# A change to a kernel

A Trainium2 kernel in Tile. Each change is traced through the code before it is run; then its result is given, and at the end why.

## The inputs

From the reference program:

~~~python
D_MODEL = 1024
BATCH = 1
SEQ = 512
DEPTH = 2
CTX_LEN = 256
GRID_W = 64
HEAD_DIM = 64
N_Q_HEADS = 8
N_KV_HEADS = 2
Q_PER_KV = N_Q_HEADS // N_KV_HEADS
ATTN_WIDTH = N_Q_HEADS * HEAD_DIM
KV_WIDTH = N_KV_HEADS * HEAD_DIM
WINDOW = 128
Q_BLOCK = 128
ROPE_BASE = 10000.0
ROPE_PAIRS_PER_AXIS = HEAD_DIM // 4
CONV_WIDTH = 256
CONV_K = 3
SSM_WIDTH = 256
SSM_GROUP = 16
SSM_GROUPS = SSM_WIDTH // SSM_GROUP
SSM_STATE = 64
MIX_WIDTH = ATTN_WIDTH + CONV_WIDTH + SSM_WIDTH
IN_WIDTH = ATTN_WIDTH + 2 * KV_WIDTH + 3 * CONV_WIDTH + SSM_WIDTH
D_FF = 4 * D_MODEL
N_MOD = 6
EPS = 1e-6
NEG_INF = -1e30
kernel_name = 'hybrid_dit_parallel_groups'
_drawn_inputs = setup_inputs
def setup_inputs(seed: int = 0) -> dict:
    key = jax.random.key(seed)
    ks = jax.random.split(key, 24)
    f32 = jnp.float32
    nrm = lambda k, shape, s: jax.random.normal(k, shape, f32) * s
    lam_im_base = jnp.pi * jnp.arange(SSM_STATE, dtype=f32)
    return {
        'x': nrm(ks[0], (BATCH, SEQ, D_MODEL), 1.0),
        'c': nrm(ks[1], (BATCH, D_MODEL), 1.0),
        'ctx': nrm(ks[2], (BATCH, CTX_LEN, D_MODEL), 1.0),
        'c_ctx': nrm(ks[3], (D_MODEL,), 1.0),
        'w_ada': nrm(ks[4], (DEPTH, D_MODEL, N_MOD * D_MODEL), 0.5 * D_MODEL ** -0.5),
        'b_ada': nrm(ks[5], (DEPTH, N_MOD * D_MODEL), 0.02),
        'norm_g': 1.0 + nrm(ks[6], (DEPTH, 4, D_MODEL), 0.02),
        'w_in': nrm(ks[7], (DEPTH, D_MODEL, IN_WIDTH), D_MODEL ** -0.5),
        'conv_w': nrm(ks[8], (DEPTH, CONV_K, CONV_WIDTH), CONV_K ** -0.5),
        'attn_sink': nrm(ks[9], (DEPTH, N_Q_HEADS), 0.5),
        'ssm_lam_re': -0.5 + nrm(ks[10], (DEPTH, 2, SSM_GROUPS, SSM_STATE), 0.01),
        'ssm_lam_im': lam_im_base + nrm(ks[11], (DEPTH, 2, SSM_GROUPS, SSM_STATE), 0.01),
        'ssm_log_dt': jax.random.uniform(ks[12], (DEPTH, 2, SSM_GROUPS), f32,
                                         minval=math.log(1e-3), maxval=math.log(1e-1)),
        'ssm_b_re': nrm(ks[13], (DEPTH, 2, SSM_GROUPS, SSM_STATE, SSM_GROUP), (2 * SSM_GROUP) ** -0.5),
        'ssm_b_im': nrm(ks[14], (DEPTH, 2, SSM_GROUPS, SSM_STATE, SSM_GROUP), (2 * SSM_GROUP) ** -0.5),
        'ssm_c_re': nrm(ks[15], (DEPTH, 2, SSM_GROUPS, SSM_GROUP, SSM_STATE), (2 * SSM_STATE) ** -0.5),
        'ssm_c_im': nrm(ks[16], (DEPTH, 2, SSM_GROUPS, SSM_GROUP, SSM_STATE), (2 * SSM_STATE) ** -0.5),
        'ssm_d': nrm(ks[17], (DEPTH, SSM_WIDTH), 1.0),
        'w_glu': nrm(ks[18], (DEPTH, SSM_WIDTH, SSM_WIDTH), SSM_WIDTH ** -0.5),
        'b_glu': nrm(ks[19], (DEPTH, SSM_WIDTH), 0.02),
        'w_out': nrm(ks[20], (DEPTH, MIX_WIDTH, D_MODEL), MIX_WIDTH ** -0.5),
        'w_mlp_in': nrm(ks[21], (DEPTH, D_MODEL, D_FF), D_MODEL ** -0.5),
        'w_mlp_out': nrm(ks[22], (DEPTH, D_FF, D_MODEL), D_FF ** -0.5),
    }
def setup_inputs(seed=0):
    import zlib
    import numpy as np
    out = dict(_drawn_inputs(seed))
    spreads = {}
    factors = {'norm_g': 2.816,
     'attn_sink': 64.0,
     'ssm_lam_re': 64.0,
     'ssm_lam_im': 34.744,
     'ssm_log_dt': 39.72,
     'ssm_b_re': 50.28,
     'ssm_b_im': 48.576,
     'ssm_c_re': 50.552,
     'ssm_c_im': 49.072,
     'b_glu': 64.0}
    for name, (base, spread) in spreads.items():
        noise = np.random.default_rng([zlib.crc32(name.encode()), seed]).standard_normal(out[name].shape)
        drawn = base * np.exp(spread * noise) if base else spread * noise
        out[name] = __import__('jax').numpy.asarray(drawn.astype(out[name].dtype))
    for name, factor in factors.items():
        out[name] = (out[name] * factor).astype(out[name].dtype)
    return out
~~~

## The kernel

This version passes the check below. Parts that the changes do not touch are left out, as marked.

~~~python
import numpy as np
from contextlib import ExitStack
import concourse.bass as bass
import concourse.tile as tile
from concourse import mybir
F32 = mybir.dt.float32
F32R = mybir.dt.float32r
BF16 = mybir.dt.bfloat16
I32 = mybir.dt.int32
AF = mybir.ActivationFunctionType
OP = mybir.AluOpType
AX = mybir.AxisListType
P = 128
D = 1024
NL = 512
NCX = 256
NT = NL + NCX
NEG = -1e30
MAGIC = 12582912.0
TS = 8
NCH = NT // TS
CCH = NCX // TS
LCH = NL // TS
def consts():
# ... lines 25 to 31 left out
    ar, ac = row[:, None] * fr, col[:, None] * fr
# ... lines 33 to 70 left out
def bc(ap, axis, n):
    return ap.unsqueeze(axis).to_broadcast(list(ap.shape[:axis]) + [n] + list(ap.shape[axis:]))
def ssm_params(E, a):
    nc, tc = E.nc, E.tc
    V, G = nc.vector, nc.gpsimd
    cst = E.cst
    E.pw = cst.tile([P, 2, 32, 9], F32, name="ssm_pw")
    E.fz = cst.tile([P, 2, 32], F32, name="ssm_fz")
    E.w8 = cst.tile([P, 2, 32], F32, name="ssm_w8")
    E.r8 = cst.tile([P, 32], F32, name="ssm_r8")
    with tc.tile_pool(name="prm", bufs=1) as pool:
        cnt = [0]
        eng = [V]
# ... lines 84 to 101 left out
        def mul(x, y, o=None):
            return tt(x, y, OP.mult, o)
        def add(x, y, o=None):
# ... lines 105 to 115 left out
        def pow2(kf):
            b = ts(kf, 127.0, OP.add)
# ... lines 118 to 122 left out
        def exp(x):
            x = ts(x, 126.0, OP.min, -126.0, OP.max)
            kf = rnd(x, 1.4426950408889634)
            r = stt(kf, -0.693359375, x, OP.mult, OP.add)
            r = stt(kf, 2.12194440e-4, r, OP.mult, OP.add)
            q = horner(r, [1 / 5040, 1 / 720, 1 / 120, 1 / 24, 1 / 6, 0.5, 1.0])
            p = ts(q, 1.0, OP.add)
            k1 = rnd(kf, 0.5)
            k2 = sub(kf, k1)
            return mul(mul(p, pow2(k1)), pow2(k2))
        def sincos(t):
            n = rnd(t, 0.6366197723675814)
            r = t
            rest = np.pi / 2
            for k in range(5):
# ... lines 138 to 140 left out
                r = stt(n, -float(part), r, OP.mult, OP.add)
            z = mul(r, r)
            q = ts(z, -1.9515295891e-4, OP.mult, 8.3321608736e-3, OP.add)
            q = mul(q, z)
            q = stt(q, -1.6666654611e-1, z, OP.add, OP.mult)
            s = stt(q, 1.0, r, OP.add, OP.mult)
            q = ts(z, 2.443315711809948e-5, OP.mult, -1.388731625493765e-3, OP.add)
            q = mul(q, z)
            q = stt(q, 4.166664568298827e-2, z, OP.add, OP.mult)
            q = stt(q, -0.5, z, OP.add, OP.mult)
            c = ts(q, 1.0, OP.add)
            ni = new(I32)
            V.tensor_copy(ni, n)
            n1 = ts(n, 1.0, OP.add)
# ... lines 155 to 163 left out
            even = ts(odd, -1.0, OP.mult, 1.0, OP.add)
            ss = ts(bit(ni, 2), -1.0, OP.mult, 1.0, OP.add)
            cs_ = ts(bit(n1i, 2), -1.0, OP.mult, 1.0, OP.add)
            so = mul(add(mul(s, even), mul(c, odd)), ss)
            co = mul(add(mul(c, even), mul(s, odd)), cs_)
            return so, co
        def cmul(ar, ai, br, bi, o_r, o_i, shape):
            t1, t2, t3, t4 = (new(shape=shape) for _ in range(4))
            mul(ar, br, t1)
            mul(ai, bi, t2)
            mul(ar, bi, t3)
            mul(ai, br, t4)
            sub(t1, t2, o_r)
            add(t3, t4, o_i)
        lp = new(shape=(P, 96))
        nc.sync.dma_start(lp, a["ssm_prm"])
        lr, li, ld = lp[:, 0:32], lp[:, 32:64], lp[:, 64:96]
# ... lines 181 to 195 stand in the diff
        pw = E.pw
        V.memset(pw[:, 0, :, 0], 1.0)
        V.memset(pw[:, 1, :, 0], 0.0)
        mul(r, cs, pw[:, 0, :, 1])
        mul(r, sn, pw[:, 1, :, 1])
        for m in (1, 2, 4):
            def bcst(ap):
                return ap if m == 1 else bc(ap, 2, m)
            src = (lambda q: pw[:, q, :, 1:1 + m]) if m > 1 else (lambda q: pw[:, q, :, 1])
# ... lines 205 to 211 stand in the diff
        mul(cr, den, E.fz[:, 0])
        mul(ci, den, E.fz[:, 1])
        r2 = mul(r, r)
        r4 = mul(r2, r2)
        mul(r4, r4, E.r8)
        ur, ui = cs, sn
        for k in range(3):
            o_r, o_i = (E.w8[:, 0], E.w8[:, 1]) if k == 2 else (new(), new())
            cmul(ur, ui, ur, ui, o_r, o_i, (P, 32))
            ur, ui = o_r, o_i
def ssm_load(E, a, l):
    nc = E.nc
    S = Env()
    S.b = E.mp.tile([P, 2, 16, 16], F32, name="ssm_b", tag="T3", bufs=2)
    S.bb = E.mp.tile([P, 2, 16, 16], F32, name="ssm_bb", tag="ssm_bb", bufs=1)
    S.c = E.mp.tile([P, 2, 2, P], F32, name="ssm_c", tag="ssm_c", bufs=1)
    nc.sync.dma_start(S.b, a["ssm_b"][l])
    nc.sync.dma_start(S.c, a["ssm_c"][l])
    nc.vector.tensor_scalar(out=S.c[:, 1], in0=S.c[:, 1], scalar1=-1.0, scalar2=None, op0=OP.mult)
    lc = slice(l * 16, l * 16 + 16)
    fr, fi = bc(E.fz[:, 0, lc], 2, 16), bc(E.fz[:, 1, lc], 2, 16)
    t1 = E.mp.tile([P, 16, 16], F32, name="ssm_t", tag="ssm_y", bufs=2)
    t2 = E.mp.tile([P, 16, 16], F32, name="ssm_t", tag="ssm_y", bufs=2)
    V = nc.vector
    V.tensor_mul(t1, S.b[:, 0], fr)
    V.tensor_mul(t2, S.b[:, 1], fi)
    V.tensor_sub(S.bb[:, 0], t1, t2)
    t1 = E.mp.tile([P, 16, 16], F32, name="ssm_t", tag="ssm_y", bufs=2)
    t2 = E.mp.tile([P, 16, 16], F32, name="ssm_t", tag="ssm_y", bufs=2)
    V.tensor_mul(t1, S.b[:, 1], fr)
    V.tensor_mul(t2, S.b[:, 0], fi)
    V.tensor_add(S.bb[:, 1], t1, t2)
    S.dd = E.mp.tile([16, 16, 16], F32, name="ssm_dd", tag="ssm_dd", bufs=1)
    dv = a["ssm_d"][l].rearrange("(o g i) -> o g i", o=1, g=16)
# ... lines 246 to 282 stand in the diff
    U = {}
    cb = E.mp.tile([P, 2, 2, 4, 2, 16], F32, name="ssm_cb", tag="ssm_cb", bufs=1)
    G.memset(cb, 0.0)
# ... lines 286 to 292 stand in the diff
        c0 = (l * 2 + d) * 8 + half * 4
        b0 = d * 8 + half * 4
        cs = slice(c0, c0 + 4)
        bs = slice(b0, b0 + 4)
        u.cs = cs
        x = E.xa([P, 2, 4, 8, 16])
# ... lines 299 to 314 stand in the diff
            pt = E.pt(E.ps)
            for k in range(4):
                nc.tensor.transpose(pt[:, k * P:(k + 1) * P], x[:, q, k].rearrange("p m j -> p (m j)"), E.ident)
            E.copy(xt[:, q].rearrange("p k c -> p (k c)"), pt)
        u.xt = xt
    for d in range(2):
        pk = E.pt(E.ps)
        for k in range(4):
            ok = pk[:, k * 32:(k + 1) * 32]
            rr = cb[:, 0, d, k].rearrange("p g i -> p (g i)")
            ri = cb[:, 1, d, k].rearrange("p g i -> p (g i)")
# ... lines 326 to 330 left out
            if d == 0:
                yy = U[1].x
                rr = cb[:, 0, 1, k].rearrange("p g i -> p (g i)")
                ri = cb[:, 1, 1, k].rearrange("p g i -> p (g i)")
# ... lines 335 to 338 left out
        ks = E.mp.tile([P, 8, 16], F32, name="ssm_k", tag="ssm_k", bufs=1)
        E.copy(ks.rearrange("p g i -> p (g i)"), pk[:, :P])
        st = E.strips[l]
        if d == 0:
            V.tensor_add(ks[:16], ks[:16], S.dd[:, half * 8:half * 8 + 8])
            E.bdma(st[7:15, :, half].rearrange("m j c -> (m j) c"), ks.rearrange("p g i -> p (g i)"))
        else:
            E.bdma(st[0:7, :, half].rearrange("m j c -> (m j) c"), ks[:112].rearrange("p g i -> p (g i)"))
    return U
def ssm_tm(E, l, half):
    tr = E.mp.tile([P, 8, 8, 16], F32, name="ssm_tr", tag="A4", bufs=E.na4)
    tm = E.mp.tile([P, 8, 8, 16], F32, name="ssm_tm", tag="ssm_tm", bufs=1)
    st = E.strips[l]
    E.bdma(tr.rearrange("p t g i -> p t (g i)"),
           bass.AP(tensor=st.tensor, offset=st.offset + half * P, ap=[[256, P], [4096, 8], [1, P]]))
    E.copy(tm, tr.rearrange("p t g i -> p g t i"))
# ... lines 355 to 361 stand in the diff
    yield
    for half in range(2):
        U = ssm_mats(E, S, 1, half)
        for d in range(2):
            E.bdma(E.sp_x[half, d], U[d].xt.rearrange("p q k c -> p (q k c)"))
        yield
        for d in range(2):
            ssm_out_mat(E, S, U[d], half, d)
# ... lines 370 to 379 stand in the diff
    for d in range(2):
        u = U[d] = Env()
        c0 = (2 + d) * 8 + half * 4
        u.cs = slice(c0, c0 + 4)
        u.xt = E.mp.tile([P, 2, 4, P], F32, name="ssm_xt", tag="B4", bufs=E.nb4)
        E.bdma(u.xt.rearrange("p q k c -> p (q k c)"), E.sp_x[half, d])
    for d in range(2):
        U[d].o = E.mp.tile([P, 2, 4, 8, 16], F32, name="ssm_o", tag="B4", bufs=E.nb4)
        E.bdma(U[d].o.rearrange("p q k t i -> p (q k t i)"), E.sp_o[half, d])
    return U
def ssm_out_mat(E, S, u, half, d):
    nc = E.nc
    V, G = nc.vector, nc.gpsimd
    cs = u.cs
    sl = slice(1, 9) if d == 0 else slice(8, 0, -1)
    pr, pi = bc(E.pw[:, 0, cs, sl], 3, 16), bc(E.pw[:, 1, cs, sl], 3, 16)
    pn = slice(half * 64, half * 64 + 64)
    cr = bc(S.c[:, 0, d, pn].rearrange("p (a i) -> p a i", i=16), 2, 8)
    ci = bc(S.c[:, 1, d, pn].rearrange("p (a i) -> p a i", i=16), 2, 8)
    o = E.mp.tile([P, 2, 4, 8, 16], F32, name="ssm_o", tag="B4", bufs=E.nb4)
# ... lines 400 to 409 stand in the diff
    nc = E.nc
    V, G = nc.vector, nc.gpsimd
    sp = {}
    for d in range(2):
        u = U[d]
        c0 = 0 if d == 0 else CCH
        pd = [E.pt(E.ps) for _ in range(2)]
        for q in range(2):
            for k in range(4):
                for g in range(2):
                    nc.tensor.matmul(pd[q][g * 64:g * 64 + 64, k * NCH:(k + 1) * NCH],
                                     u.xt[:, q, k, g * 64:g * 64 + 64],
                                     u_t[:, half * 8 + 2 * k + g, c0:c0 + NCH], start=True, stop=True)
# ... lines 423 to 443 stand in the diff
        if d == 0:
            zs, off = slice(0, n), 1
            G.memset(s[:, :, :, 0:1], 0.0)
# ... lines 447 to 460 stand in the diff
    return sp
def ssm_read(E, U, tm, sp, u_t, half, y_d, lat_only):
    nc = E.nc
    V = nc.vector
    lo = CCH if lat_only else 0
    n = NCH - lo
    pys = [E.pt(E.ps) for _ in range(2)]
    for k in range(4):
        def out(g):
            return pys[g][:, k * n:(k + 1) * n]
        for g in range(2):
            g8 = 2 * k + g
            nc.tensor.matmul(out(g), tm[:, g8].rearrange("p t i -> p (t i)"), u_t[:, half * 8 + g8, lo:NCH], start=True, stop=False,
                             skip_group_check=True)
        for d in range(2):
            for q in range(2):
                for g in range(2):
                    rows = slice(g * 64, g * 64 + 64)
                    nc.tensor.matmul(out(g), U[d].o[rows, q, k].rearrange("p t i -> p (t i)"),
                                     sp[d][rows, q, k, lo:NCH], start=False, stop=d == 1 and q == 1,
                                     skip_group_check=True)
    for b, py in enumerate(pys):
# ... lines 483 to 491 stand in the diff
        E.bdma(y_d[:, :, g0:g0 + 7:2, lo:NCH].rearrange("t i g c -> (t i) g c"), gl)
def ssm_glu(E, pool, a, l, y_d, lat_only, put):
    nc = E.nc
    V = nc.vector
    lo = CCH if lat_only else 0
    n = NCH - lo
    wg = E.t2([P, 2, 256])
    nc.sync.dma_start(wg.rearrange("p k c -> p (k c)"), a["w_glu"][l])
    bg = E.bglu[:, 2 * l:2 * l + 2]
    for th in range(2):
        tsl = slice(th * 4, th * 4 + 4)
        yc = []
        for k in range(2):
            y = pool.tile([P, 4, NCH], F32, name="glu_y", tag="p3", bufs=E.np3)[:, :, :n]
            E.bdma(y, y_d[tsl, k * 8:(k + 1) * 8, :, lo:NCH].rearrange("t i g c -> (i g) t c"))
            yc.append(y)
        for m in range(2):
# ... lines 509 to 512 left out
            sg = pool.tile([P, 4, NCH], F32, name="glu_s", tag="p3", bufs=E.np3)[:, :, :n]
            nc.scalar.activation(sg, o, AF.Tanh, bias=bg[:, m:m + 1], scale=0.25)
            V.tensor_scalar(out=sg, in0=sg, scalar1=0.25, scalar2=0.25, op0=OP.mult, op1=OP.add)
            put(m, th, sg, yc[m], lo)
def setup(E, tc, a):
    E.tc, E.nc = tc, tc.nc
    E.copy = lambda o, i: E.nc.scalar.copy(o, i)
    E.bdma = lambda o, i: E.nc.sync.dma_start(o, i)
    E.pt = lambda tag: E.pp.tile([P, 1024 if tag == 'q' else 512], F32, name="ps_" + tag, tag=E.pb[tag][1],
                                 bufs=E.pb[tag][0])
    E.f4 = lambda shape, dt=F32: E.f4p.tile(shape, dt, name="f4", tag="f4", bufs=E.nf4)
    E.t2 = lambda shape, dt=F32: E.sm.tile(shape, dt, name="t2", tag="t2", bufs=4)
    E.g4 = lambda shape, dt=F32: E.g4p.tile(shape, dt, name="g4", tag="g4", bufs=E.ng4)
    E.p3 = lambda shape, dt=F32: E.ap.tile(shape, dt, name="p3", tag="p3", bufs=E.np3)
def rsqrt_mean(E, ss, tag="rs"):
    V = E.nc.vector
# ... lines 529 to 532 left out
        V.tensor_scalar(out=o, in0=x, scalar1=s1, scalar2=s2, op0=op0, op1=op1)
    ts(v, ss, 1.0 / D, OP.mult, 1e-6, OP.add)
    V.tensor_scalar(out=t.bitcast(I32), in0=v.bitcast(I32), scalar1=1, scalar2=None, op0=OP.logical_shift_right)
    ts(z.bitcast(I32), t.bitcast(I32), -1.0, OP.mult, float(0x5F1FFFF9), OP.add)
# ... lines 537 to 544 left out
    V.scalar_tensor_tensor(out=z, in0=t, scalar=2.38924456, in1=z, op0=OP.subtract, op1=OP.mult)
    zvz()
    ts(r, t, -0.375 * k ** 5, OP.mult, 1.25 * k ** 3, OP.add)
    V.tensor_mul(r, r, t)
    V.scalar_tensor_tensor(out=r, in0=r, scalar=1.875 * k, in1=z, op0=OP.subtract, op1=OP.mult)
    return r
def wtile(E, shape, dt=F32):
    return E.wp.tile(shape, dt, name="w", tag="w", bufs=E.nw)
def wload(E, views):
    nc = E.nc
    raws, out = [], []
    for v in views:
        raws.append(wtile(E, [P, 1024]))
        nc.sync.dma_start(raws[-1], v)
# ... lines 559 to 565 stand in the diff
    return [[x.rearrange("p (k c) -> p k c", k=k) for x in hl] for hl in wload(E, [w[b0 + i] for i in range(n)])]
def w_out_load(E, l, half):
    return [x for b in (0, 2) for x in blocks(E, E.a["w_out"][l, half], b, 2, 2)]
# ... lines 569 to 572 left out
def sq_sum(E, x, acc, dump=None):
    if dump is None:
        dump = E.sm.tile([P, 512], BF16, name="dump", tag="dump", bufs=2)[:, :x.shape[1]]
    E.nc.scalar.activation(dump, x, AF.Square, accum_out=acc)
def new_ss(E):
    return E.sm.tile([P, 2, 2], F32, name="ss", tag="ss", bufs=6)
def residual(E, hs, fs, r, dst, first=None, last=False):
    nc = E.nc
    ss = E.sm.tile([P, 2], F32, name="ss2", tag="ss2", bufs=4)
    for k, (h, f) in enumerate(zip(hs, fs)):
        for x, cs in ([(f, slice(0, D))] if first is None else [(first[k], slice(0, 512)), (f[:, 512:], slice(512, D))]):
            nc.vector.scalar_tensor_tensor(out=h[:, cs], in0=x, scalar=r[:, k:k + 1], in1=h[:, cs], op0=OP.mult,
                                           op1=OP.add)
        nc.sync.dma_start(dst[k], h)
        if k and last:
            nc.vector.tensor_tensor_reduce(out=f, in0=h, in1=h, scale=1.0, scalar=0.0, op0=OP.mult, op1=OP.add,
# ... lines 589 to 592 left out
    for k, (h, f) in enumerate(zip(hs, fs)):
        if k and last:
            nc.vector.tensor_scalar(out=f, in0=h, scalar1=r[:, k:k + 1], scalar2=None, op0=OP.mult)
        else:
            nc.scalar.mul(f, h, r[:, k:k + 1])
class Cols:
# ... lines 599 to 602 left out
    def __call__(self, q, kc, ts=slice(None)):
        return self.t[q][kc // self.per][:, kc % self.per, ts]
def transpose_mod(E, xn, w, A, sh, dst, ts=slice(None), tag='m', mode=None, ks=range(8)):
# ... lines 606 to 608 left out
    for k in ks:
        pt = E.pt(tag)[:, :n]
        for i, x in enumerate(xn):
            nc.tensor.transpose(pt[:, i * P:(i + 1) * P], x[:, k * P:(k + 1) * P], E.ident)
        a_, s_ = A[:, w, k:k + 1], sh[:, w, k:k + 1]
# ... lines 614 to 628 stand in the diff
    nc = E.nc
    E.cT = E.cst.tile([P, 8, 32], F32, name="cT")
    E.vecs = E.cst.tile([P, 64], F32, name="vecs")
    E.bglu = E.cst.tile([P, 4], F32, name="bglu")
    nc.sync.dma_start(E.vecs, a["vecs"])
    t = E.sm.tile([P, 16], F32, name="c_t")
    nc.scalar.activation(t, E.vecs[:, :16], AF.Tanh, scale=0.5)
    nc.vector.tensor_scalar(out=t, in0=t, scalar1=0.5, scalar2=0.5, op0=OP.mult, op1=OP.add)
# ... lines 637 to 640 left out
def ada_layer(E, a, l):
# ... lines 642 to 645 left out
    M.gd = E.tc.dram_tile([2, 2, D], F32, name=f"gd{l}")
    return M
def ada_slice(E, a, M, l, s):
    nc = E.nc
    V = nc.vector
    for kc in range(8):
        raw = [wtile(E, [P, 1024]) for _ in range(2)]
        for k in range(2):
            c0 = s * 2048 + k * 1024
            nc.sync.dma_start(raw[k], a["w_ada"][l, kc * P:(kc + 1) * P, c0:c0 + 1024])
        if kc == 0:
            pa = E.pt('a')
        for k in range(2):
            for b in range(4):
                nc.tensor.matmul(pa[32 * b:32 * b + 32, k * 256:(k + 1) * 256], E.cT[:, kc],
                                 raw[k][:, b * 256:(b + 1) * 256], start=kc == 0 and k == 0, stop=kc == 7,
# ... lines 662 to 668 stand in the diff
    V.tensor_add(rows, rows, pa)
    pt = E.pt('a')
    for q in range(4):
        nc.tensor.transpose(pt[:, q * P:(q + 1) * P], rows[:, q * P:(q + 1) * P], E.ident)
# ... lines 673 to 675 left out
    if s != 1:
        k = 0 if s == 0 else 1
        o = 8 if s == 0 else 0
        V.scalar_tensor_tensor(out=M.A[k], in0=M.mod[s][:, :, o:o + 8], scalar=1.0, in1=bc(M.gpre[:, k], 1, 2),
                               op0=OP.add, op1=OP.mult)
    if s != 0:
        k = s - 1
        gp = E.t2([P, 512])[:, :256]
        nc.gpsimd.memset(gp, 0.0)
        for b in range(4):
            gv = a["norm_g"][l, 1 + 2 * k, b * 256:(b + 1) * 256].rearrange("(o c) -> o c", o=1)
            nc.sync.dma_start(gp[32 * b:32 * b + 2], gv.to_broadcast([2, 256]))
        V.tensor_mul(gp, gp, rows[:, k * 256:(k + 1) * 256])
        for b in range(4):
            nc.sync.dma_start(M.gd[k, :, b * 256:(b + 1) * 256], gp[32 * b:32 * b + 2])
def ada_half(E, a, M, l, h, rows):
    nc = E.nc
    V = nc.vector
# ... lines 694 to 700 stand in the diff
                             start=kc == 0, stop=kc == 7)
    rows = rows[:, h]
    V.tensor_add(rows, rows, pa[:, :256])
    pt = E.pt('a')
    for q in range(2):
        nc.tensor.transpose(pt[:, q * P:(q + 1) * P], rows[:, q * P:(q + 1) * P], E.ident)
# ... lines 707 to 710 left out
    ks = slice(h * 4, h * 4 + 4)
    V.scalar_tensor_tensor(out=M.A[0][:, :, ks], in0=mv[:, :, 1], scalar=1.0, in1=bc(M.gpre[:, 0, ks], 1, 2),
                           op0=OP.add, op1=OP.mult)
def load_gate(E, M, k, w):
    g = E.f4([P, D])
    E.nc.sync.dma_start(g, M.gd[k, w:w + 1].to_broadcast([P, D]))
    return g
def attn_q(E, kv, q):
# ... lines 719 to 725 left out
    for e in range(2):
        a_, b_ = slice(64 * e, 64 * e + 64), slice(64 - 64 * e, 128 - 64 * e)
        nc.scalar.copy(qs[a_, :, e], pv[a_])
        nc.vector.tensor_sub(qs[b_, :, e], pv[a_], qs[a_, :, e].bitcast(F32))
    return qs
def attn_scores(E, blk, kv, qs, lat, kt):
    nc = E.nc
    V = nc.vector
# ... lines 734 to 739 left out
    mx, nm, sm, es = (st[:, k] for k in range(4))
    for i in range(4):
# ... lines 742 to 744 left out
        if nl:
            rk = slice(keys[0] * P, (keys[0] + nl) * P)
# ... lines 747 to 750 left out
        V.tensor_tensor_reduce(out=p[i][:, :nk * P], in0=pq[:, l0:768],
                               in1=E.mask[:, moff:moff + nk].rearrange("p a b -> p (a b)"), scale=0.125,
                               scalar=-3e38, op0=OP.add, op1=OP.max, accum_out=mx[:, i:i + 1])
    h4 = slice(kv * 4, kv * 4 + 4)
    V.scalar_tensor_tensor(out=nm, in0=mx, scalar=-1.0, in1=E.nsink[:, h4], op0=OP.mult, op1=OP.min)
# ... lines 756 to 763 left out
        V.tensor_scalar(out=p[i][:, :nk * P], in0=p[i][:, :nk * P], scalar1=sm[:, i:i + 1], scalar2=None,
                        op0=OP.mult)
    return p, keys
def attn_values(E, kv, p, keys, v, mix):
    nc = E.nc
    V = nc.vector
    nk = len(keys)
    pts = E.ap.tile([P, 5, 512], F32, name="pts", tag="pts", bufs=1)
    for j in range(nk):
# ... lines 773 to 775 left out
        (V.tensor_copy if j % 2 else E.copy)(pts[:, j], pt)
    po = E.pt('t')
    for j in range(nk):
        vv = v[:, keys[j], kv * 64:(kv + 1) * 64]
        pr = pts[:, j].rearrange("p (a e t) -> p a e t", a=2, e=2)
        for e in range(2):
            nc.tensor.matmul(po[e * 64:(e + 1) * 64, :256], vv, pr[:, :, e], start=j == 0, stop=j == nk - 1)
    pv = po[:, :256].rearrange("p (a t) -> p a t", a=2)
    mh, ml = mix(0), mix(1)
    nc.scalar.copy(mh, pv)
    V.tensor_sub(ml, pv, mh.bitcast(F32))
def rope(E, out, src, t, nh):
    nc = E.nc
    V = nc.vector
    C, S = E.rope[:, t, 0], E.rope[:, t, 1]
    sv = src.rearrange("p (h x) -> p h x", h=nh)
    ov = out.rearrange("p (h x) -> p h x", h=nh)
    V.tensor_mul(ov, sv, bc(C, 1, nh))
# ... lines 794 to 797 left out
    for f in range(2):
        V.tensor_mul(t4[:, :, :, f], s4[:, :, :, 1 - f], bc(S4[:, :, f], 1, nh))
    nc.gpsimd.tensor_add(out, out, tmp[:, :nh * 64])
def hybrid_kernel(tc, a, out):
    E = Env()
    setup(E, tc, a)
# ... lines 804 to 816 stand in the diff
        E.sm = ctx.enter_context(tc.tile_pool(name="sm", bufs=1))
        E.wp = ctx.enter_context(tc.tile_pool(name="wp", bufs=1))
        E.f4p = ctx.enter_context(tc.tile_pool(name="f4p", bufs=1))
        E.ident = E.cst.tile([P, P], F32, name="ident")
        nc.sync.dma_start(E.ident, a["k_ident"])
        E.strips = [tc.dram_tile([15, 16, 2, P], F32, name=f"strips{l}") for l in range(2)]
        E.a, E.out = a, out
        E.h_in = [a["x"][0, t * P:(t + 1) * P] for t in range(4)] + [a["ctx"][0, t * P:(t + 1) * P] for t in range(2)]
        hd = tc.dram_tile([3, 6, P, D], F32, name="h_d")
        E.h_d = [[E.h_in[t] for t in range(6)]] + [[hd[k, t] for t in range(6)] for k in range(3)]
        E.Ms = [None, None]
# ... lines 828 to 833 left out
    E.pb = {tag: (n, f"{i}{tag}") for i, (tag, n) in enumerate(bufs.items())}
    return E.tc.tile_pool(name="ps" + name, bufs=1, space=bass.MemoryType.PSUM, reuse_waits="tile")
def block(E, l, cols):
    tc, nc, a = E.tc, E.nc, E.a
    with psum_phase(E, f"w{l}", s=3, a=1, m=4) as E.pp, \
# ... lines 839 to 849 stand in the diff
            tc.tile_pool(name=f"prep{l}", bufs=1, reuse_waits="tile") as E.mp:
        E.ps, E.nb4 = 'a', 2
        E.xa = E.f4
# ... lines 853 to 857 left out
def startup(E):
    nc, a = E.nc, E.a
    V, G = nc.vector, nc.gpsimd
# ... lines 861 to 864 left out
    E.Ms = [ada_layer(E, a, l) for l in range(2)]
# ... lines 866 to 872 left out
    for t in (4, 5, 0, 1, 2, 3):
        if t % 2:
            nc.scalar.mul(xs[t], xs[t], r[:, t:t + 1])
        else:
# ... lines 877 to 883 stand in the diff
    for h in range(2):
        ada_half(E, a, M, 0, h, rows)
        if h:
# ... lines 887 to 890 left out
        for w in (1, 0):
            if h == 0:
                cols[w] = Cols(E, E.f4, NCX if w else NL)
# ... lines 894 to 902 stand in the diff
    for kc in ks:
        mm3(E.nc, pt, wh[:, kc], wl[:, kc], A(0, kc), A(1, kc), kc == 0, kc == 7)
def u_proj(E, l, cols, tag, order):
    nc = E.nc
    E.u_d = E.tc.dram_tile([8, 16, 16, P], F32, name=f"u_d{l}")
# ... lines 908 to 920 left out
    for part in parts:
        for sg, m, h in part:
# ... lines 923 to 927 left out
            if sg == 0:
                nc.scalar.copy(us[m][:, :, CCH:NCH], v)
            else:
                nc.scalar.copy(us[m][:, :, :CCH], v)
                nc.vector.tensor_copy(us[m][:, :, NCH:], v)
        yield
    for m in range(2):
        E.bdma(E.u_d[:, m * 8:(m + 1) * 8].rearrange("t i g c -> (i g) t c"), us[m])
def phase_w(E, l, cols):
    nc, a, tc = E.nc, E.a, E.tc
    V, G = nc.vector, nc.gpsimd
# ... lines 939 to 942 left out
    y_d = tc.dram_tile([8, 16, 16, NCH], F32, name=f"y_d{l}")
# ... lines 944 to 952 left out
        pt = E.pt('m')[:, :n]
        cols_proj(E, pt, w, m, A)
        return pt
# ... lines 956 to 966 stand in the diff
    zs, mC = {}, {}
    nsg = 2 if both else 1
    def conv(part, w):
        for m in range(2):
            if part == "cc":
                zs[m] = E.f4([P, 516 + NCX])
                G.memset(zs[m], 0.0)
            for sg in range(nsg):
# ... lines 975 to 977 left out
                z = zs[m]
                if part == "cc":
                    nc.scalar.copy(z[:, o + 1:o + n + 1], pt)
                elif part == "cx":
                    V.tensor_mul(z[:, o + 1:o + n + 1], z[:, o + 1:o + n + 1], pt)
# ... lines 983 to 989 stand in the diff
                else:
                    if sg == 0:
                        mC[m] = [E.f4([P, NT], F32R) for _ in range(2)]
                    cs = slice(NL if sg else 0, (NL if sg else 0) + n)
# ... lines 994 to 1012 stand in the diff
    else:
        U1 = ssm_fill(E, 1)
        s1 = ssm_scan(E, S, U1, u_t, l, 1, not both)
        conv("cc", wcc)
        ssm_read(E, U0, t0, s0, u_t, 0, y_d, not both)
    t1 = ssm_tm(E, l, 1)
# ... lines 1019 to 1021 left out
    ssm_read(E, U1, t1, s1, u_t, 1, y_d, not both)
    step(sn[4])
    conv("cb", wcb)
    st = Env()
    st.mC, st.y_d = mC, y_d
    return st
def phase_a(E, l, cols, st):
    nc, a = E.nc, E.a
    V, G = nc.vector, nc.gpsimd
# ... lines 1031 to 1033 left out
    E.mask = E.ap.tile([P, 9, P], F32, name="mask")
    E.rope = E.ap.tile([P, 4, 2, 64], F32, name="ropet")
    nc.sync.dma_start(E.mask, a["k_mask"])
    nc.sync.dma_start(E.rope, a["k_rope"])
    E.nsink = E.sm.tile([P, 8], F32, name="nsink", tag="nsink", bufs=1)
    sv = a["attn_sink"][l].rearrange("(o c) -> o c", o=1)
    nc.sync.dma_start(E.nsink, sv.to_broadcast([P, 8]))
    V.tensor_scalar(out=E.nsink, in0=E.nsink, scalar1=-1.0, scalar2=None, op0=OP.mult)
# ... lines 1042 to 1044 left out
    def rows_proj(t, ws, n):
# ... lines 1046 to 1048 left out
        for wh, wl in ws:
            for k in range(wh.shape[1]):
                js = slice(j * P, (j + 1) * P)
# ... lines 1052 to 1054 left out
    for grp in ((4, 5), (0, 1, 2, 3)):
        ks = []
        for t in grp:
            pt = rows_proj(t, wkv, 256)
            nc.scalar.copy(vt[:, t], pt[:, P:])
            k = E.p3([P, 2, 2, 64])
            if t < 4:
                kr = E.p3([P, P])
                rope(E, kr, pt[:, :P], t, 2)
                G.tensor_copy(k, bc(kr.rearrange("p (h x) -> p h x", h=2), 2, 2))
            else:
                V.tensor_copy(k, bc(pt[:, :P].rearrange("p (h x) -> p h x", h=2), 2, 2))
            ks.append(k)
        for kv in range(2):
            pt = E.pt('t')
            n = len(grp) * P
            for i, k in enumerate(ks):
                nc.tensor.transpose(pt[:, i * P:(i + 1) * P], k[:, kv].rearrange("p e x -> p (e x)"), E.ident)
            ts = slice(0, NL) if len(grp) == 4 else slice(NL, NT)
            nc.scalar.copy(kt[0][:, kv, ts], pt[:, :n])
# ... lines 1075 to 1092 left out
        for c0, c1, cs in (((CCH, NCH, slice(0, NL)), (0, CCH, slice(NL, NT))) if both else ((0, LCH, slice(0, NL)),)):
# ... lines 1094 to 1155 left out
    V, G = nc.vector, nc.gpsimd
# ... lines 1157 to 1195 left out
def phase_mlp(E, l, cols):
    nc, a = E.nc, E.a
    V, G = nc.vector, nc.gpsimd
# ... lines 1199 to 1211 left out
    def mlp1(h1, c, w, sg, part=None):
# ... lines 1213 to 1220 left out
        V.scalar_tensor_tensor(out=s, in0=pt, scalar=0.0, in1=s, op0=OP.max, op1=OP.mult)
        hi, lo = (h1[sg][q](c)[:, ts] for q in range(2))
# ... lines 1223 to 1232 left out
    for g in range(8):
# ... lines 1234 to 1262 left out
        for t in order:
# ... lines 1264 to 1279 left out
            for hf in range(2):
                cs = slice(hf * 512, (hf + 1) * 512)
# ... lines 1282 to 1302 left out
            elif l == 1 and t:
                ks = slice(0, 2) if t == 1 else slice(t % 2, t % 2 + 1)
# ... lines 1305 to 1309 left out
                for q, h, r in late:
                    for hf in range(2):
                        cs = slice(hf * 512, (hf + 1) * 512)
# ... lines 1313 to 1331 left out
~~~

## The check

Each version is built for the chip and then run in the instruction-level simulator with its race detector on. The run must end, and the outputs must be finite and agree with the reference within bounds. A version can fail by a data race, a semaphore race, a deadlock, NaN or inf, wrong values, a read of memory that it has not written, or a refusal by the build. The simulator fills memory that was never written with NaN and refuses most reads of bytes that still belong to an earlier tile. Tile gives a tile its slot at its first write; tiles of one tag take their slots in the order in which the code first writes them, while other ready work may be reordered; a deadlock over slots is found when the kernel is built.

## Change 1, to the kernel above

~~~diff
--- before.py
+++ after.py
@@ -181,15 +181,11 @@
         mx = tt(stt(lr, -1.0, lr, OP.mult, OP.max), stt(li, -1.0, li, OP.mult, OP.max), OP.max)
         rn = new()
         V.reciprocal(rn, mx)
-        eng[0] = G
         ar, ai = mul(lr, rn), mul(li, rn)
         den = add(mul(ar, ar), mul(ai, ai))
-        eng[0] = V
         V.reciprocal(den, den)
-        eng[0] = G
         den = mul(den, rn)
         nai = ts(ai, -1.0, OP.mult)
-        eng[0] = V
         dt = exp(ld)
         r = exp(mul(lr, dt))
         sn, cs = sincos(mul(li, dt))
@@ -205,7 +201,6 @@
             dst = (lambda q: pw[:, q, :, m + 1:2 * m + 1]) if m > 1 else (lambda q: pw[:, q, :, 2])
             cmul(src(0), src(1), bcst(pw[:, 0, :, m]), bcst(pw[:, 1, :, m]), dst(0), dst(1),
                  (P, 32) if m == 1 else (P, 32, m))
-        eng[0] = G
         nre = ts(pw[:, 0, :, 1], 1.0, OP.subtract)
         cr, ci = new(), new()
         cmul(nre, pw[:, 1, :, 1], ar, nai, cr, ci, (P, 32))
@@ -246,37 +241,25 @@
     nc.sync.dma_start(S.dd, dv.to_broadcast([16, 16, 16]))
     V.tensor_mul(S.dd, S.dd, bc(E.ident[:16, :16], 1, 16))
     return S
-def ssm_table(E, l, d, a0, na, tab):
+def ssm_table(E, c0, n, tab):
     nc = E.nc
     V, G = nc.vector, nc.gpsimd
-    c0 = (l * 2 + d) * 8 + a0
-    cs = slice(c0, c0 + na)
-    tb = tab if d == 0 else tab[:, :, :, ::-1]
-    G.memset(tb[:, 0, :, 0:1], 1.0)
-    G.memset(tb[:, 1, :, 0:1], 0.0)
-    wr, wi = E.w8[:, 0, cs], E.w8[:, 1, cs]
+    cs = slice(c0, c0 + n)
+    G.memset(tab[:, 0, :, 0:1], 1.0)
+    G.memset(tab[:, 1, :, 0:1], 0.0)
+    V.tensor_copy(tab[:, :, :, 1], E.w8[:, :, cs])
     m = 1
-    while m < NCH:
-        n = min(m, NCH - m)
-        wrb, wib = bc(wr, 2, n), bc(wi, 2, n)
-        t1 = E.mp.tile([P, 8, 32], F32, name="ssm_tt", tag="ssm_y", bufs=2)[:, :na, :n]
-        t2 = E.mp.tile([P, 8, 32], F32, name="ssm_tt", tag="ssm_y", bufs=2)[:, :na, :n]
-        ar, ai = tb[:, 0, :, 0:n], tb[:, 1, :, 0:n]
-        o_r, o_i = tb[:, 0, :, m:m + n], tb[:, 1, :, m:m + n]
-        V.tensor_mul(o_r, ar, wrb)
-        G.tensor_mul(t1, ai, wib)
-        V.tensor_sub(o_r, o_r, t1)
-        G.tensor_mul(o_i, ar, wib)
-        G.tensor_mul(t2, ai, wrb)
-        V.tensor_add(o_i, o_i, t2)
-        m *= 2
-        if m < NCH:
-            nw = E.mp.tile([P, 4, 8], F32, name="ssm_w", tag="ssm_w", bufs=2)[:, :, :na]
-            V.tensor_mul(nw[:, 2], wr, wr)
-            V.tensor_mul(nw[:, 3], wi, wi)
-            V.tensor_sub(nw[:, 0], nw[:, 2], nw[:, 3])
-            V.scalar_tensor_tensor(out=nw[:, 1], in0=wr, scalar=2.0, in1=wi, op0=OP.mult, op1=OP.mult)
-            wr, wi = nw[:, 0], nw[:, 1]
+    while m < NCH - 1:
+        k = min(m, 24, NCH - 1 - m)
+        t = E.mp.tile([P, 2, n, 24], F32, name="ssm_tt", tag="T3", bufs=2)[:, :, :, :k]
+        a, o = tab[:, :, :, 1:1 + k], tab[:, :, :, m + 1:m + 1 + k]
+        br, bi = (bc(tab[:, q, :, m], 2, k) for q in range(2))
+        for q in range(2):
+            V.tensor_mul(o[:, q], a[:, q], br)
+            V.tensor_mul(t[:, q], a[:, 1 - q], bi)
+        V.tensor_sub(o[:, 0], o[:, 0], t[:, 0])
+        V.tensor_add(o[:, 1], o[:, 1], t[:, 1])
+        m += k
 def ssm_mats(E, S, l, half):
     nc = E.nc
     V, G = nc.vector, nc.gpsimd
@@ -286,7 +269,7 @@
     for g in range(2):
         sl = slice(g * 64, g * 64 + 64)
         for q in range(2):
-            G.tensor_copy(cb[sl, q, :, :, g], S.c[sl, q, :, half * 64:half * 64 + 64].rearrange(
+            nc.scalar.copy(cb[sl, q, :, :, g], S.c[sl, q, :, half * 64:half * 64 + 64].rearrange(
                 "p d (a i) -> p d a i", i=16))
     for d in range(2):
         u = U[d] = Env()
@@ -299,16 +282,14 @@
         sl = slice(0, 8) if d == 0 else slice(7, None, -1)
         pr, pi = bc(E.pw[:, 0, cs, sl], 3, 16), bc(E.pw[:, 1, cs, sl], 3, 16)
         br, bi = bc(S.bb[:, 0, bs], 2, 8), bc(S.bb[:, 1, bs], 2, 8)
-        def cm(o_r, o_i, xr, xi, yr, yi, neg):
-            t = E.mp.tile([P, 4, 8, 16], F32, name="ssm_m", tag="T3", bufs=2)
-            V.tensor_mul(o_r, xr, yr)
-            G.tensor_mul(t, xi, yi)
-            V.tensor_sub(o_r, o_r, t)
-            t = E.mp.tile([P, 4, 8, 16], F32, name="ssm_m", tag="T3", bufs=2)
-            G.tensor_mul(o_i, xr, yi)
-            G.tensor_mul(t, xi, yr)
-            V.tensor_add(o_i, o_i, t) if not neg else V.tensor_sub(o_i, t, o_i)
-        cm(x[:, 0], x[:, 1], pr, pi, br, bi, False)
+        t = E.mp.tile([P, 4, 8, 16], F32, name="ssm_m", tag="T3", bufs=2)
+        V.tensor_mul(x[:, 0], pr, br)
+        V.tensor_mul(t, pi, bi)
+        V.tensor_sub(x[:, 0], x[:, 0], t)
+        t = E.mp.tile([P, 4, 8, 16], F32, name="ssm_m", tag="T3", bufs=2)
+        V.tensor_mul(x[:, 1], pr, bi)
+        V.tensor_mul(t, pi, br)
+        V.tensor_add(x[:, 1], x[:, 1], t)
         u.x = x
         xt = E.mp.tile([P, 2, 4, P], F32, name="ssm_xt", tag="B4", bufs=E.nb4)
         for q in range(2):
@@ -355,7 +336,7 @@
     return tm
 def ssm_spill(E):
     nc = E.nc
-    E.sp_t = E.tc.dram_tile([2, P, 2, 8, NCH], F32, name="sp_t")
+    E.sp_t = E.tc.dram_tile([P, 2, 16, NCH], F32, name="sp_t")
     E.sp_x = E.tc.dram_tile([2, 2, P, 1024], F32, name="sp_x")
     E.sp_o = E.tc.dram_tile([2, 2, P, 1024], F32, name="sp_o")
     S = ssm_load(E, E.a, 1)
@@ -370,10 +351,10 @@
             E.bdma(E.sp_o[half, d], U[d].o.rearrange("p q k t i -> p (q k t i)"))
         yield
         for d in range(2):
-            a0 = half * 4
+            c0 = d * 8 + half * 4
             tab = E.mp.tile([P, 2, 4, NCH], F32, name="ssm_tab", tag="B4", bufs=E.nb4)
-            ssm_table(E, 1, d, a0, 4, tab)
-            E.bdma(E.sp_t[d, :, :, a0:a0 + 4], tab)
+            ssm_table(E, 16 + c0, 4, tab)
+            E.bdma(E.sp_t[:, :, c0:c0 + 4], tab)
         yield
 def ssm_fill(E, half):
     U = {}
@@ -400,10 +381,10 @@
     t1 = E.mp.tile([P, 4, 8, 16], F32, name="ssm_m", tag="T3", bufs=2)
     t2 = E.mp.tile([P, 4, 8, 16], F32, name="ssm_m", tag="T3", bufs=2)
     V.tensor_mul(o[:, 0], pr, cr)
-    G.tensor_mul(t1, pi, ci)
+    V.tensor_mul(t1, pi, ci)
     V.tensor_add(o[:, 0], o[:, 0], t1)
-    G.tensor_mul(o[:, 1], pr, ci)
-    G.tensor_mul(t2, pi, cr)
+    V.tensor_mul(o[:, 1], pr, ci)
+    V.tensor_mul(t2, pi, cr)
     V.tensor_sub(o[:, 1], o[:, 1], t2)
     u.o = o
 def ssm_scan(E, S, U, u_t, l, half, lat_only):
@@ -423,21 +404,23 @@
         dr, di = (pd[q][:, :4 * NCH].rearrange("p (k c) -> p k c", k=4) for q in range(2))
         z = E.mp.tile([P, 2, 4, NCH], F32, name="ssm_z", tag="ssm_z", bufs=2)
         t = E.mp.tile([P, 2, 4, NCH], F32, name="ssm_zt", tag="T3", bufs=2)
-        tc_, ts_ = (S.tab[d][:, q, half * 4:half * 4 + 4] for q in range(2))
+        ks = slice(d * 8 + half * 4, d * 8 + half * 4 + 4)
+        rv = slice(None) if d == 0 else slice(None, None, -1)
+        tc_, ts_ = (S.tab[:, q, ks, rv] for q in range(2))
         V.tensor_mul(z[:, 0], dr, tc_)
         V.tensor_mul(t[:, 0], di, ts_)
         V.tensor_mul(z[:, 1], di, tc_)
         V.tensor_mul(t[:, 1], dr, ts_)
-        G.tensor_add(z[:, 0], z[:, 0], t[:, 0])
-        G.tensor_sub(z[:, 1], z[:, 1], t[:, 1])
-        zo = E.mp.tile([P, 2, 4, NCH], F32, name="ssm_zo", tag="ssm_z", bufs=2)
+        V.tensor_add(z[:, 0], z[:, 0], t[:, 0])
+        V.tensor_sub(z[:, 1], z[:, 1], t[:, 1])
+        rz = E.mp.tile([P, 4, NCH], F32, name="ssm_rz", tag="T3", bufs=2)
+        V.tensor_copy(rz, bc(E.r8[:, u.cs], 2, NCH))
+        e = 0 if d == 0 else NCH - 1
+        G.memset(rz[:, :, e:e + 1], 0.0)
+        rf = rz.rearrange("p k c -> p (k c)")[:, rv]
         for q in range(2):
-            for k in range(4):
-                r8 = E.r8[:, u.cs.start + k:u.cs.start + k + 1].to_broadcast([P, NCH])
-                i, o = z[:, q, k], zo[:, q, k]
-                if d == 1:
-                    i, o = i[:, ::-1], o[:, ::-1]
-                V.tensor_tensor_scan(o, r8, i, 0.0, OP.mult, OP.add)
+            zq = z[:, q].rearrange("p k c -> p (k c)")[:, rv]
+            V.tensor_tensor_scan(zq, rf, zq, 0.0, OP.mult, OP.add)
         s = E.mp.tile([P, 2, 4, NCH + CCH], F32, name="ssm_s", tag="A4", bufs=E.na4)
         t = E.mp.tile([P, 2, 4, NCH], F32, name="ssm_zt", tag="T3", bufs=2)
         n = NCH - 1
@@ -447,14 +430,13 @@
         else:
             zs, off = slice(1, NCH), CCH
             G.memset(s[:, :, :, CCH + n:CCH + n + 1], 0.0)
-        V.tensor_mul(s[:, 0, :, off:off + n], zo[:, 0, :, zs], tc_[:, :, zs])
-        G.tensor_mul(t[:, 0, :, :n], zo[:, 1, :, zs], ts_[:, :, zs])
-        V.tensor_mul(s[:, 1, :, off:off + n], zo[:, 0, :, zs], ts_[:, :, zs])
-        G.tensor_mul(t[:, 1, :, :n], zo[:, 1, :, zs], tc_[:, :, zs])
-        V.tensor_sub(s[:, 0, :, off:off + n], s[:, 0, :, off:off + n], t[:, 0, :, :n])
-        G.tensor_add(s[:, 1, :, off:off + n], s[:, 1, :, off:off + n], t[:, 1, :, :n])
+        so, tn = s[:, :, :, off:off + n], t[:, :, :, :n]
+        V.tensor_mul(so, z[:, :, :, zs], bc(tc_[:, :, zs], 1, 2))
+        V.tensor_mul(tn, z[:, :, :, zs], bc(ts_[:, :, zs], 1, 2))
+        V.tensor_sub(so[:, 0], so[:, 0], tn[:, 1])
+        V.tensor_add(so[:, 1], so[:, 1], tn[:, 0])
         if d == 1 and not lat_only:
-            G.tensor_copy(s[:, :, :, 0:CCH], s[:, :, :, NCH:NCH + CCH])
+            nc.scalar.copy(s[:, :, :, 0:CCH], s[:, :, :, NCH:NCH + CCH])
         sp[d] = s
         if l == 0:
             ssm_out_mat(E, S, u, half, d)
@@ -483,9 +465,8 @@
         py = py[:, :4 * n].rearrange("p (g c) -> p g c", g=4)
         y2 = E.mp.tile([P, 4, NCH], F32, name="ssm_y2", tag="ssm_y", bufs=2)[:, :, :n]
         gl = E.mp.tile([P, 4, NCH], F32, name="ssm_gl", tag="ssm_y", bufs=2)[:, :, :n]
-        nc.scalar.activation(y2, py, AF.Square)
-        V.tensor_scalar(out=y2, in0=y2, scalar1=0.044715, scalar2=1.0, op0=OP.mult, op1=OP.add)
-        V.tensor_mul(y2, y2, py)
+        nc.scalar.activation(y2, py, AF.Square, scale=0.21145921591594)
+        V.scalar_tensor_tensor(out=y2, in0=y2, scalar=1.0, in1=py, op0=OP.add, op1=OP.mult)
         nc.scalar.activation(y2, y2, AF.Tanh, scale=0.7978845608028654)
         V.scalar_tensor_tensor(out=gl, in0=y2, scalar=1.0, in1=py, op0=OP.add, op1=OP.mult)
         g0 = half * 8 + b
@@ -559,7 +540,7 @@
     for turn, raw in enumerate(raws):
         hi, lo = (wtile(E, [P, 1024], F32R) for _ in range(2))
         nc.scalar.copy(hi, raw)
-        (nc.gpsimd if turn % 2 else nc.vector).tensor_sub(lo, raw, hi.bitcast(F32))
+        (nc.gpsimd if turn % 2 and E.wpool else nc.vector).tensor_sub(lo, raw, hi.bitcast(F32))
         out.append((hi, lo))
     return out
 def blocks(E, w, b0, n, k):
@@ -614,15 +595,15 @@
         hi, lo = dst(0, k, ts), dst(1, k, ts)
         full = E.t2([P, 512])[:, :n]
         p = mode[k]
-        if p in "op":
+        if p in "ope":
             nc.scalar.activation(hi, pt, AF.Identity, bias=s_, scale=a_)
-        if p == "a":
+        if p in "ae":
             nc.scalar.activation(full, pt, AF.Identity, bias=s_, scale=a_)
         else:
             nc.vector.tensor_scalar(out=full, in0=pt, scalar1=a_, scalar2=s_, op0=OP.mult, op1=OP.add)
         if p == "a":
             nc.vector.tensor_copy(hi, full)
-        elif p not in "op":
+        elif p not in "ope":
             nc.scalar.copy(hi, full)
         (nc.gpsimd if p in "pab" else nc.vector).tensor_sub(lo, full, hi.bitcast(F32))
 def ada_init(E, a):
@@ -662,7 +643,7 @@
                                  skip_group_check=True)
         yield
     rows = E.t2([P, 512])
-    V.memset(rows, 0.0)
+    nc.gpsimd.memset(rows, 0.0)
     bias = a["b_ada"][l, s * 2048:(s + 1) * 2048].rearrange("(o k b j) -> b o k j", o=1, k=2, b=4)
     for b in range(4):
         nc.sync.dma_start(rows[32 * b:32 * b + 2].rearrange("p (k j) -> p k j", k=2), bias[b].to_broadcast([2, 2, 256]))
@@ -694,7 +675,7 @@
     w = a["w_ada"][l].rearrange("r (s c) -> r s c", c=D)
     pa = E.pt('a')
     for kc in range(8):
-        raw = wtile(E, [P, 2, 512])
+        raw = E.mp.tile([P, 2, 512], F32, name="ada_w", tag="B4", bufs=E.nb4) if h else wtile(E, [P, 2, 512])
         nc.sync.dma_start(raw, w[kc * P:(kc + 1) * P, 0:2, h * 512:(h + 1) * 512])
         for b in range(4):
             nc.tensor.matmul(pa[32 * b:32 * b + 32, :256], E.cT[:, kc], raw[:, b // 2, b % 2 * 256:][:, :256],
@@ -804,13 +785,13 @@
     nc = E.nc
     V, G = nc.vector, nc.gpsimd
     E.nw, E.nf4, E.ng4, E.np3 = 10, 19, 12, 8
-    E.smode = "oppooppo"
+    E.smode = "eoeoeoeo"
     E.pmode = "abababab"
     E.mmode = "adadadad"
     E.nqs, E.ps = 3, 's'
     E.vlag, E.vfirst, E.plag, E.qa = 1, True, (3, 3), (6, 4)
     E.nada, E.ada1 = 2, {4: 4, 5: 4, 6: 4, 7: 4}
-    E.steps = ((2, 2, 2, 5, 6), (1, 1, 1, 3, 4))
+    E.steps = ((0, 2, 2, 5, 8), (1, 1, 1, 3, 4))
     E.npr = {1: 3, 2: 2, 3: 2}
     with ExitStack() as ctx:
         E.cst = ctx.enter_context(tc.tile_pool(name="cst", bufs=1))
@@ -839,11 +820,13 @@
             tc.tile_pool(name=f"ssm{l}", bufs=1, reuse_waits="tile") as E.mp:
         E.ps, E.na4, E.nb4 = 's', 3 + l, 4
         E.xa = lambda shape: E.mp.tile(shape, F32, name="ssm_x", tag="A4", bufs=E.na4)
+        E.wpool = False
         if l == 0:
             cols = startup(E)
         st = phase_w(E, l, cols)
     with psum_phase(E, f"a{l}", m=2, t=2, q=2) as E.pp, \
             tc.tile_pool(name=f"att{l}", bufs=1, reuse_waits="tile") as E.ap:
+        E.wpool = True
         phase_a(E, l, cols, st)
     with psum_phase(E, f"m{l}", m=3, a=1, q=2) as E.pp, \
             tc.tile_pool(name=f"mlp{l}", bufs=1, reuse_waits="tile") as E.g4p, \
@@ -877,7 +860,7 @@
             V.tensor_scalar(out=xs[t], in0=xs[t], scalar1=r[:, t:t + 1], scalar2=None, op0=OP.mult)
     cols = [None, None]
     rows = E.f4([P, 2, 256])
-    V.memset(rows, 0.0)
+    G.memset(rows, 0.0)
     for b in range(4):
         bv = a["b_ada"][0, b // 2 * D:(b // 2 + 1) * D].rearrange("(o h j c) -> j o h c", o=1, h=2, j=2)[b % 2]
         nc.sync.dma_start(rows[32 * b:32 * b + 2], bv.to_broadcast([2, 2, 256]))
@@ -894,9 +877,10 @@
             transpose_mod(E, [xs[t] for t in ((4, 5) if w else range(4))], w, M.A[0], M.mod[0][:, :, 0:8], cols[w], tag='s',
                           mode=E.smode, ks=range(h * 4, h * 4 + 4))
     drain(E.up)
-    E.S = ssm_load(E, a, 0)
+    S = E.S = ssm_load(E, a, 0)
+    S.tab = E.mp.tile([P, 2, 16, NCH], F32, name="ssm_tab")
+    ssm_table(E, 0, 16, S.tab)
     E.U0 = ssm_mats(E, E.S, 0, 0), ssm_tm(E, 0, 0)
-    E.U1 = ssm_mats(E, E.S, 0, 1)
     return cols
 def cols_proj(E, pt, w, m, A, ks=range(8)):
     wh, wl = w[m]
@@ -956,11 +940,10 @@
     cw = E.vecs[:, 48 + 6 * l:54 + 6 * l].rearrange("p (j m) -> p j m", j=3)
     u_t = E.mp.tile([P, 16, P], F32, name="u_t")
     S = E.S if l == 0 else Env()
-    S.tab = [E.mp.tile([P, 2, 8, NCH], F32, name=f"ssm_tab{d}") for d in range(2)]
     if l == 1:
+        S.tab = E.mp.tile([P, 2, 16, NCH], F32, name="ssm_tab")
         U0, t0 = ssm_fill(E, 0), ssm_tm(E, 1, 0)
-        for d in range(2):
-            E.bdma(S.tab[d], E.sp_t[d])
+        E.bdma(S.tab, E.sp_t)
     else:
         U0, t0 = E.U0
     E.bdma(u_t, E.u_d.rearrange("t i g c -> (t i) g c"))
@@ -983,7 +966,7 @@
                     if sg == 0:
                         zs["y", m] = E.f4([P, NT])
                     y = zs["y", m][:, (NL if sg else 0):][:, :n]
-                    V.tensor_scalar(out=y, in0=z[:, o:o + n], scalar1=cw[:, 0, m:m + 1], scalar2=None, op0=OP.mult)
+                    nc.scalar.mul(y, z[:, o:o + n], cw[:, 0, m:m + 1])
                     for j in (1, 2):
                         V.scalar_tensor_tensor(out=y, in0=z[:, o + j:o + j + n], scalar=cw[:, j, m:m + 1], in1=y,
                                                op0=OP.mult, op1=OP.add)
@@ -994,19 +977,16 @@
                     y = zs["y", m][:, cs]
                     V.tensor_mul(y, y, pt)
                     nc.scalar.copy(mC[m][0][:, cs], y)
-                    G.tensor_sub(mC[m][1][:, cs], y, mC[m][0][:, cs].bitcast(F32))
+                    V.tensor_sub(mC[m][1][:, cs], y, mC[m][0][:, cs].bitcast(F32))
     sn = E.steps[l]
     step(sn[0])
     wcc = blocks(E, wc, 2, 2, 8)
     step(sn[1])
     wcx = blocks(E, wc, 4, 2, 8)
     step(sn[2])
-    if l == 0:
-        for d in range(2):
-            ssm_table(E, 0, d, 0, 8, S.tab[d])
     s0 = ssm_scan(E, S, U0, u_t, l, 0, not both)
     if both:
-        U1 = E.U1
+        U1 = ssm_mats(E, S, 0, 1)
         ssm_read(E, U0, t0, s0, u_t, 0, y_d, not both)
         conv("cc", wcc)
         s1 = ssm_scan(E, S, U1, u_t, l, 1, not both)
~~~

### Trace

1. Hunks in order.
- `ssm_params`: the `eng[0] = G` switches go, so all of it runs on VectorE.
- `ssm_table`: rewritten; one unreversed table over `n` columns, scratch in tag T3, tags `ssm_w`/`ssm_tt` dropped.
- `ssm_mats`: `cb` is filled by ScalarE; the `cm` helper is inlined on VectorE with T3 scratch.
- `ssm_spill`: `sp_t` becomes `[P, 2, 16, NCH]`.
- `ssm_out_mat`: GpSimd products move to VectorE.
- `ssm_scan`: one flat scan per q with a decay tile `rz` (T3), in place in `z`.
- `ssm_read`: the GELU square is folded into a scale.
- `wload`: `E.wpool` gate. `transpose_mod`: mode "e".
- `ada_slice`, `startup`: memsets on GpSimd. `ada_half`: h=1 weights in tag B4.
- `hybrid_kernel`: `smode`, `steps`. `block`: sets `E.wpool`.
- `startup`: builds `S.tab`, no longer builds `E.U1`. `phase_w`: `S.tab` handling, ScalarE conv tap, VectorE `mC` low part, and `U1 = ssm_mats(E, S, 0, 1)` after the first scan.

2. `ssm_table`, NCH = 96. Index 0 is 1 and index 1 is w. Trips: m=1 k=1 writes 2; m=2 k=2 writes 3..4; m=4 writes 5..8; m=8 writes 9..16; m=16 k=16 writes 17..32; m=32 k=24 writes 33..56; m=56 writes 57..80; m=80 k=min(80,24,15)=15 writes 81..95; m=95 stops. Each uses `tab[..., m]` = w^m and `1:1+k`, both already written, so index m+j gets w^(m+j). Products: o0 = ar·br − ai·bi, o1 = ai·br + ar·bi. The values are right.

3. Table layout. Is column order kept? For l=0, `E.w8` columns 0..15 are d·8+a; for l=1, 16 + d·8 + half·4, spilled to `c0:c0+4`. The scan reads `ks = d*8 + half*4 ..+4`, with `rv` reversed for d=1. The old table stored w^(95−c) at c for d=1; the new reversed view returns the same. T3 scratch is 2·16·24·4 = 3072 bytes, equal to `ssm_zt` (768·4 = 3072). `S.tab` is 12288 bytes, equal to two old 6144-byte tables.

4. Flat scan. Do the four k rows leak into one another? `rz` is r8 broadcast, then `rz[:, :, e:e+1]` is 0. Forward, flat positions 0, 96, 192, 288 multiply the state by 0; reversed, e=95 is met first in each row. Each row restarts as with initial 0.0. The scan reads and writes the same element at the same step. The memset of `rz` follows the copy in program order on overlapping bytes, and Tile carries that dependency. T3 sequence t, rz, t, t1, t2 on two slots: each predecessor's readers stand earlier in the code.

5. Rotation back: so0 = z0·tc − z1·ts and so1 = z1·tc + z0·ts, as before. Patterns have three free dims, as `ssm_mats` products do. GELU: 0.21145921591594² ≈ 0.044715, so (y2+1)·py agrees. In `transpose_mod`, "e" writes `hi` and `full` on ScalarE and `lo` on VectorE; every mode letter still writes both. `steps` sums 0+2+2+5+8 = 17, as 2+2+2+5+6 = 17.

6. `ada_half` at h=1: eight tiles of 2·512·4 = 4096 bytes in B4, whose `ssm_xt` is also 4096 bytes. `E.nb4` is 4 before `startup`. Each is freed by its matmuls, which need no later tile. `E.wpool = False` is set before `startup`, so the name exists. GpSimd is kept off PSUM: the Trainium skill bars it there, and the added GpSimd memsets hit SBUF only.

7. Moved `ssm_mats(E, S, 0, 1)`: does it fit its slots? In block 0, `E.na4 = 3 + l` = 3, and `E.xa` uses tag A4. A4 first writes in code order, after the two `us` tiles of `u_proj`:
- #1, #2: x of half 0, d=0 and 1.
- #3: `ssm_tr` of `ssm_tm(E, 0, 0)`.
- #4, #5: `s` of the half-0 scan, d=0 and 1.
- #6, #7: x of half 1, d=0 and 1, now after the scan.

8. Slots by hand. #4 and #5 take the slots of #1 and #2, which are free after the `pk` matmuls of half 0. #6 takes the slot of #3 after the copy into `tm`. #7 needs #4, #5 or #6 released. #4 and #5 are `sp[0]` and `sp[1]`; their last reader is the matmul `sp[d][rows, q, k, lo:NCH]` in `ssm_read(E, U0, t0, s0, ...)`, which stands after the `ssm_mats` call. #6 is held too: the pk loop at d=0 uses its own x together with `yy = U[1].x`, and that loop comes after both x tiles.

9. Could `ssm_read` simply be scheduled ahead, since its operands are ready? Its outputs are `pys = [E.pt(E.ps) for _ in range(2)]`, tag 's' in PSUM (`s=3`, `E.ps = 's'`). The half-1 `ssm_mats` first writes, in the same tag: pt d0 q0, pt d0 q1, pt d1 q0, pt d1 q1, pk d0, pk d1; only then come the two `pys`. Tiles of one tag are first written in code order. pt d1 q0 is written by a transpose whose input is x of d=1, which is #7.

10. The cycle: #7 waits for a release of `sp`; that release waits for `ssm_read`; `ssm_read` waits for its `pys` turn behind pt d1 q0; pt d1 q0 waits for #7. More free PSUM banks would not break it, as the order within the tag holds it.

11. Was this cycle closed before? Previously `E.U1 = ssm_mats(E, E.S, 0, 1)` ran in `startup`, so A4 went, after the two `us` tiles of `u_proj`, x, x, tr, x, x, s, s, and `ssm_read` followed the scan with no x between. For l=1, `na4` is 4 and `ssm_fill` takes no A4 tile, so that branch takes tr and four `s` with no such wait. B4 in block 0 holds two `o` and two new `xt` in four slots, so it adds no stall.

12. Remaining: the ScalarE `cb` copies keep partitions 0..63 and 64..127 with matching shapes; `mC` low part and conv tap have the same operands on other engines, with Tile ordering them. The body of `step` is left out.

13. Ranking: arithmetic, table layout and scan resets hold up. The slot cycle in steps 7 to 10 does not depend on timing and would be met when slots are assigned during the build, before any value is computed. The forecast is a deadlock over A4 and PSUM tag 's' in block 0.

Verdict before the run: it deadlocks (chance of passing: 6 in 100).

### Result

The version deadlocked.

~~~text
DeadlockException: Deadlock detected!
Tile nsink_9766 (needed by I-9767, InstDMACopy from kernel.py::1020) is waiting for a slot of tag 'nsink' (without tag= or offset=, a tile's tag is its name) of pool 'sm' (bufs=1); all of that tag's slots are held by nsink_2028.
Tile ssm_x_1200 (needed by I-1202, InstTensorTensor from kernel.py::286) is waiting for a slot of tag 'A4' of pool 'ssm0' (bufs=3); all of that tag's slots are held by ssm_s_1108, ssm_s_1155, ssm_x_1178.
Tile w_2278 (needed by I-2280, InstTensorCopy from kernel.py::542) is waiting for a slot of tag 'w' (without tag= or offset=, a tile's tag is its name) of pool 'wp' (bufs=10); all of that tag's slots are held by w_2035, w_2036, w_2039, w_2040, w_2266, w_2267, w_2270, w_2271, w_2274, w_2276.
If the tiles on a line above must be live at the same time, raise bufs= for their tag or give some of them another tag.
  line 1308, in kernel: with tile.TileContext(nc, schedule_with_timeline_sim=True) as tc:
~~~

## Trying a fix

Steps 7 to 10 found it: `ssm_x_1200` is A4 tile #7, and the holders `ssm_s_1108`, `ssm_s_1155`, `ssm_x_1178` are #4, #5 and #6, with bufs=3. Reading half 0 before building half 1 lets #7 wait only on earlier code; the other two lines follow.

~~~diff
--- before.py
+++ after.py
@@ -987,6 +987,6 @@
     s0 = ssm_scan(E, S, U0, u_t, l, 0, not both)
     if both:
+        ssm_read(E, U0, t0, s0, u_t, 0, y_d, not both)
         U1 = ssm_mats(E, S, 0, 1)
-        ssm_read(E, U0, t0, s0, u_t, 0, y_d, not both)
         conv("cc", wcc)
         s1 = ssm_scan(E, S, U1, u_t, l, 1, not both)
~~~

After the two `us` tiles of `u_proj`, A4 becomes x, x, tr, s, s, x, x, s, s, tr on three slots, each waiting on readers earlier in the code. The `pys` precede half 1's transposes in tag 's'. In B4, half 1's `xt` follow half 0's, and its `o` tiles follow `ssm_read`. No space is added. The risk left is a fault elsewhere in the large change, such as in numerics or left-out lines, that the deadlock hid; a pass is likely. Chance of passing: 87 in 100.

The patched version passed the check.

The run confirms the reordered calls; the patched version was not run on a chip. The patch cures the fault with its own order and no added space. It gives up placing half 1's `ssm_mats` ahead of half 0's `ssm_read`; the move out of `startup` stays. A fourth `A4` slot in block 0 would also break the counted cycle, at 4096 more bytes per partition, whose fit was not tested. No hunk was tested alone.

## Why change 1 failed

The deciding rule is Tile's, as the check states it: tiles of one tag are first written in code order. It puts the PSUM outputs of `ssm_read` behind the transposes of an `ssm_mats` that stands before it in the code. The kernel before the change was protected because `E.U1` was built in `startup`, before any `ssm_s` tile existed.

On a chip. The build stops while the instructions are being ordered, so no program exists and nothing reaches a chip.

The trace in hindsight. Steps 7 to 10 decided it: the A4 order, the three holders, and the PSUM tag that keeps `ssm_read` behind.

Step 1 is false in "tags `ssm_w`/`ssm_tt` dropped": only the tag `ssm_w` goes. `ssm_tt` is a tile name, which stays; its tag was `ssm_y` and is now `T3`. The verdict does not rest on this.

The result leaves the scan, table and GELU arithmetic of steps 2 to 5 untested in the failing version; the patched version, which differs only in the swapped calls, carries them unchanged and passes. The body of `step` stayed unseen and was not needed.

To carry over. When a call that takes slots of a tag is moved between a producer and the last reader of tiles in that same tag, list the tag's first writes in code order against its slot count, and check whether the reader's own output tile (here PSUM) must queue behind the moved call.
